# A change to a kernel

A Trainium2 kernel in Tile. Each change is traced through the code before it is run; then its result is given, and at the end why.

## The inputs

From the reference program:

~~~python
D_MODEL = 1024
BATCH = 1
SEQ = 2048
DEPTH = 1
DEC_BATCH = 1
DEC_SEQ = 32
PAST_LEN = 256
CHUNK = 64
BAND_CHUNKS = 8
A_WINDOW = BAND_CHUNKS * CHUNK
N_HEADS_A = 8
HEAD_DIM_A = 64
WIDTH_A = N_HEADS_A * HEAD_DIM_A
REL_CLIP = 256
N_HEADS_B = 4
KEY_DIM_B = 64
VAL_DIM_B = 128
WIDTH_BK = N_HEADS_B * KEY_DIM_B
WIDTH_BV = N_HEADS_B * VAL_DIM_B
GATE_RANK = 16
GATE_TAU = 16.0
GLA_BLOCK = 16
N_MEM = 256
N_HEADS_MEM = 4
HEAD_DIM_MEM = D_MODEL // N_HEADS_MEM
D_FF = -(-(8 * D_MODEL) // (3 * 256)) * 256
MIX_WIDTH = WIDTH_A + WIDTH_BV
IN_SIZES = (WIDTH_A, WIDTH_A, WIDTH_A, WIDTH_BK, WIDTH_BK, WIDTH_BV, GATE_RANK, WIDTH_BV)
IN_OFFSETS = tuple(int(v) for v in np.cumsum(IN_SIZES)[:-1])
IN_WIDTH = sum(IN_SIZES)
EPS = 1e-6
kernel_name = "hybrid_chunkband_gla_stream_step"
_drawn_inputs = setup_inputs
def setup_inputs(seed: int = 0) -> dict:
    key = jax.random.key(seed)
    ks = iter(jax.random.split(key, 40))
    nrm = lambda shape, scale: jax.random.normal(next(ks), shape, jnp.float32) * scale
    gain = lambda shape: 1.0 + nrm(shape, 0.05)
    a_keep = min(A_WINDOW, PAST_LEN)
    L = DEPTH
    return {
        "x_prompt": nrm((BATCH, SEQ, D_MODEL), 1.0),
        "x_sample": nrm((DEC_BATCH, DEC_SEQ, D_MODEL), 1.0),
        "mem_prompt": nrm((BATCH, N_MEM, D_MODEL), 1.0),
        "cache_a_k": nrm((L, DEC_BATCH, a_keep, N_HEADS_A, HEAD_DIM_A), 1.0),
        "cache_a_v": nrm((L, DEC_BATCH, a_keep, N_HEADS_A, HEAD_DIM_A), 1.0),
        "state_gla": nrm((L, DEC_BATCH, N_HEADS_B, KEY_DIM_B, VAL_DIM_B), 1.0),
        "cache_mem_k": nrm((L, DEC_BATCH, N_MEM, N_HEADS_MEM, HEAD_DIM_MEM), 1.0),
        "cache_mem_v": nrm((L, DEC_BATCH, N_MEM, N_HEADS_MEM, HEAD_DIM_MEM), 1.0),
        "g_pre_mix": gain((L, D_MODEL)),
        "w_in": nrm((L, D_MODEL, IN_WIDTH), D_MODEL ** -0.5),
        "rel_bias": nrm((L, N_HEADS_A, 2 * REL_CLIP + 1), 0.2),
        "w_alpha2": nrm((L, GATE_RANK, WIDTH_BK), GATE_RANK ** -0.5),
        "b_alpha": nrm((L, WIDTH_BK), 0.1),
        "g_gla_out": gain((L, WIDTH_BV)),
        "w_o": nrm((L, MIX_WIDTH, D_MODEL), MIX_WIDTH ** -0.5),
        "g_post_mix": gain((L, D_MODEL)),
        "g_pre_mem": gain((L, D_MODEL)),
        "g_mem": gain((L, D_MODEL)),
        "w_mq": nrm((L, D_MODEL, D_MODEL), D_MODEL ** -0.5),
        "w_mk": nrm((L, D_MODEL, D_MODEL), D_MODEL ** -0.5),
        "w_mv": nrm((L, D_MODEL, D_MODEL), D_MODEL ** -0.5),
        "w_mo": nrm((L, D_MODEL, D_MODEL), D_MODEL ** -0.5),
        "g_post_mem": gain((L, D_MODEL)),
        "g_pre_ffn": gain((L, D_MODEL)),
        "w_ffn_gate": nrm((L, D_MODEL, D_FF), D_MODEL ** -0.5),
        "w_ffn_up": nrm((L, D_MODEL, D_FF), D_MODEL ** -0.5),
        "w_ffn_down": nrm((L, D_FF, D_MODEL), D_FF ** -0.5),
        "g_post_ffn": gain((L, D_MODEL)),
    }
def setup_inputs(seed=0):
    import zlib
    import numpy as np
    out = dict(_drawn_inputs(seed))
    spreads = {}
    factors = {}
    for name, (base, spread) in spreads.items():
        noise = np.random.default_rng([zlib.crc32(name.encode()), seed]).standard_normal(out[name].shape)
        drawn = base * np.exp(spread * noise) if base else spread * noise
        out[name] = __import__('jax').numpy.asarray(drawn.astype(out[name].dtype))
    for name, factor in factors.items():
        out[name] = (out[name] * factor).astype(out[name].dtype)
    return out
~~~

## The kernel

This version passes the check below. Parts that the changes do not touch are left out, as marked.

~~~python
from contextlib import contextmanager, ExitStack
from functools import partial
from random import Random
from heapq import heapify, heappop, heappush
import concourse.bass as bass
import concourse.tile as tile
from concourse import mybir
from concourse._compat import with_exitstack
F32 = mybir.dt.float32
F32R = mybir.dt.float32r
AF = mybir.ActivationFunctionType
ALU = mybir.AluOpType
AX = mybir.AxisListType
PSUM = bass.MemoryType.PSUM
SBUF = bass.MemoryType.SB
DRAM = bass.MemoryType.DRAM
P = 128
# ... lines 18 to 20 left out
TS = 32
T = TP + TS
HA = 8
HB = 4
# ... lines 25 to 40 left out
class Order:
# ... lines 42 to 56 left out
    def whole(self):
        at = len(self.block.bb.instructions)
        yield
        self.wholes.append((at, len(self.block.bb.instructions)))
    @contextmanager
    def shifted(self, by):
        at = len(self.block.bb.instructions)
# ... lines 64 to 130 left out
    def _cells(ap):
        shape = list(ap.tensor.shape)
# ... lines 133 to 139 left out
        row = 1
        for s in shape[1:]:
            row *= s
        runs = [ap.offset % row]
# ... lines 144 to 170 left out
        self.mode, self.link, self.back_link, last_pe = [], [], [], None
        self.tiles = []
# ... lines 173 to 184 left out
        for at, ins in enumerate(traced):
# ... lines 186 to 267 left out
        same = [x for x in heap if self.mode[x[1]] == mode]
# ... lines 269 to 311 left out
        wanted, mode, since = None, None, {}
# ... lines 313 to 414 left out
    def queue(self):
# ... lines 416 to 420 left out
        for turn in range(self.PASSES + self.DRAWS + 1):
# ... lines 422 to 429 left out
            whole = max(fin)
# ... lines 431 to 449 left out
def encoder_step(ctx, tc, ins, outs):
    nc = tc.nc
    ACT, DVE, POOL, SP = nc.scalar, nc.vector, nc.gpsimd, nc.sync
    PE = nc.tensor
# ... lines 454 to 457 left out
    issue_order = Order(tc)
# ... lines 459 to 461 left out
    with tc.high_priority(offset=2 * PRI):
# ... lines 463 to 476 left out
        (lo_eng or DVE).tensor_tensor(out=lo, in0=src, in1=hi.bitcast(F32), op=ALU.subtract)
    def split_own(m, on_pool):
        ACT.copy(m[:, 0], m[:, 1].bitcast(F32))
        (POOL if on_pool else DVE).tensor_tensor(out=m[:, 1], in0=m[:, 1].bitcast(F32), in1=m[:, 0].bitcast(F32), op=ALU.subtract)
# ... lines 481 to 484 left out
    def norm_fm(pool, pspool, xs, n, name, tag="dense", direct=False):
# ... lines 486 to 492 left out
        acc = pool.tile([P, n], F32, tag="nacc", name=name + "_acc")
# ... lines 494 to 511 left out
        with tc.high_priority(offset=PRI):
# ... lines 513 to 529 left out
        for (lh, ll), (rh, rl) in parts:
# ... lines 531 to 570 left out
    HK = KT // 2
# ... lines 572 to 574 left out
    def add(eng, out, a, b):
        eng.tensor_tensor(out=out, in0=a, in1=b, op=ALU.add)
# ... lines 577 to 606 left out
        with tc.high_priority(offset=2 * PRI):
# ... lines 608 to 610 left out
    with ExitStack() as ph:
# ... lines 612 to 618 left out
        kp = pool("pk", 1)
        px = pool("ppx", 3, space=PSUM)
        py = pool("ppy", 3, space=PSUM)
        pt = pool("ppt", 2, space=PSUM)
        with tc.high_priority(offset=3 * PRI):
# ... lines 624 to 649 left out
                    rst[c] = nrm.tile([P, 400], F32, tag="rs", name=f"xr{b}_{c}")[:, :h]
# ... lines 651 to 727 left out
        def weights_tm(col, low, name, tail):
            W = 264 if low else 256
# ... lines 730 to 763 left out
        def fm_unit(b, ops, col, name):
# ... lines 765 to 773 left out
            X = px.tile([P, 512], F32, tag="px", name=name + "_X")[:, :h]
            Y = py.tile([P, 512], F32, tag="py", name=name + "_Y")[:, :h]
            Z = py.tile([P, 512], F32, tag="py", name=name + "_Z")[:, :h]
# ... lines 777 to 791 left out
        def tm_unit(b, ops, tail, col, low, dst, name):
            s, h = PB[b]
            W = 264 if low else 256
            nt = h // P
            st = [stage(f"{name}_st{c}")[:, : nt * 2 * W].rearrange("p (t a m) -> p t a m", t=nt, a=2) for c in range(2)]
            bank = lambda p_, tag, nm: [p_.tile([P, 512], F32, tag=tag, name=f"{name}_{nm}{t}")[:, :W] for t in range(nt)]
            def seven():
# ... lines 799 to 804 left out
                X, Y = bank(px, "px", "X"), bank(py, "py", "Y")
# ... lines 806 to 825 left out
                Z = bank(py, "py", "Z")
# ... lines 827 to 837 left out
            def eight():
                w = {}
                with tc.high_priority(offset=PRI):
                    for kh in range(2):
                        for kq in range(2):
                            r = wtile(f"{name}_r{kh}{kq}")[:, : 4 * W].rearrange("p (k a m) -> p k a m", k=2, a=2)
                            SP.dma_start(r, ins["w_tma" if low else "w_tmb"][kq, kh].rearrange("p (k a m) -> p k a m", k=2, a=2))
                            for a in range(2):
                                w[a, kh, kq] = wsplit(r[:, :, a], f"{name}_s{kh}{kq}{a}")
                for c in range(2):
                    banks = [bank(px, "px", f"X{c}"), bank(py, "py", f"Y{c}")]
                    for kh in range(2):
                        for t in range(nt):
                            for a in range(2):
                                mm3(banks[a][t], [((ops[kh, c][0][:, k, t * P : t * P + P], ops[kh, c][1][:, k, t * P : t * P + P]), tuple(x[:, k % 2] for x in w[a, kh, k // 2])) for k in range(HK)], kh == 0, kh == 1)
                    for t in range(nt):
                        for a in range(2):
                            out(ACT.mul, st[c][:, t, a], banks[a][t], r0[:, c, h + t : h + t + 1])
            T = seven() if b else eight()
            lt = kp.tile([16, 800], F32, tag="lt", name=name + "_low") if low else None
# ... lines 858 to 871 left out
            if tail is not None:
                sl = cpp.tile([P, 800], F32, tag="cp", name=name + "_tail")[:32, : 2 * W].rearrange("p (a m) -> p a m", a=2)
                for a in range(2):
                    ACT.copy(sl[:, a], T[a][:32, :W])
# ... lines 876 to 881 left out
            if low:
                lh, ll = (cpp.tile([P, 800], F32R, tag="cp", name=f"{name}_low{i}")[:16, : 2 * h] for i in range(2))
                split(lh, ll, lt[:, : 2 * h])
                for i, part in enumerate((lh, lh, ll)):
                    SP.dma_start(glow[b][16 * i : 16 * i + 16], part.bitcast(F32))
        def queries(b, ops, u):
            st = fm_unit(b, ops, u * 256, f"wqa{b}_{u}")
            n = st.shape[2]
            hi = stage(f"qh{b}_{u}", F32R)[:, : 2 * n].rearrange("p (a n) -> p a n", a=2)
            lo = stage(f"ql{b}_{u}", F32R)[:, : 2 * n].rearrange("p (a n) -> p a n", a=2)
            for a in range(2):
                c = 2 * u + a
                ACT.mul(hi[:, a], st[:, a], -0.125)
                DVE.scalar_tensor_tensor(out=lo[:, a], in0=st[:, a], scalar=-0.125, in1=hi[:, a].bitcast(F32), op0=ALU.mult, op1=ALU.subtract)
                for e in range(2):
                    own = slice(e * 64, e * 64 + 64)
# ... lines 898 to 900 left out
        def keys(b, ops, u):
            st = fm_unit(b, ops, 512 + u * 256, f"wka{b}_{u}")
            n = st.shape[2]
            hi = stage(f"kh{b}_{u}", F32R)[:, : 2 * n].rearrange("p (a n) -> p a n", a=2)
            lo = stage(f"kl{b}_{u}", F32R)[:, : 2 * n].rearrange("p (a n) -> p a n", a=2)
            for a in range(2):
                c = 2 * u + a
                split(hi[:, a], lo[:, a], st[:, a])
                for e in range(2):
                    own, oth = slice(e * 64, e * 64 + 64), slice(64 - e * 64, 128 - e * 64)
# ... lines 911 to 920 left out
        def gates(b, ops, u):
            st = fm_unit(b, ops, 2576 + u * 256, f"wr{b}_{u}")
            for a in range(2):
# ... lines 924 to 928 left out
                DVE.scalar_tensor_tensor(out=st[:, a], in0=st[:, a], scalar=ggla[:, c : c + 1], in1=sg, op0=ALU.mult, op1=ALU.mult)
                SP.dma_start(sgd[b][c * P : (c + 1) * P, :], st[:, a])
        def bias_rows():
# ... lines 932 to 936 left out
            DVE.tensor_scalar(out=rb[:, 1], in0=rb[:, 0], scalar1=rb[:, 0, 0:1], scalar2=-1.0, op0=ALU.subtract, op1=ALU.mult)
            SP.dma_start(biasd, rb[:, 1])
        def bias_copies(h):
            row = biasd[h : h + 1, 256:]
            SP.dma_start(turned_rows[h], bass.AP(tensor=row.tensor, offset=row.offset, ap=[[0, P], [1, 512]]))
        def mem_norm():
# ... lines 943 to 949 left out
            def scale():
# ... lines 951 to 956 left out
                for kh in range(2):
                    for kk in range(HK):
                        k = kh * HK + kk
                        DVE.scalar_tensor_tensor(out=raw[kh][:, kk], in0=raw[kh][:, kk], scalar=gains["g_mem"][:, k : k + 1], in1=r, op0=ALU.mult, op1=ALU.mult)
# ... lines 961 to 963 left out
        with tc.high_priority(offset=2 * PRI):
# ... lines 965 to 988 left out
    DVE.tensor_scalar(out=g16, in0=gains["g_pre_mem"], scalar1=0.0625, scalar2=None, op0=ALU.mult)
    wph = ctx.enter_context(ExitStack())
    wp = wph.enter_context(tc.tile_pool(name="wpool", bufs=4, **RW))
    with ExitStack() as ph:
# ... lines 993 to 998 left out
        kp = pool("ac", 1)
        up = pool("au", 4)
        PRT, RCP = 4, 1
        gp = pool("ag", 1)
        pb = pool("apb", 2, space=PSUM)
        pq = pool("apq", 2, space=PSUM)
        po_ = pool("apo", 1, space=PSUM)
        pm = pool("apm", 2, space=PSUM)
        pd = pool("apd", 1, space=PSUM)
        def xtile(name):
            return xp.tile([P, 1088], F32, tag="xw", name=name)
        def load_mov(src, n, name, order=range(KT), on_pool=True):
            mv = {}
            for k in order:
                mv[k] = mp.tile([P, 2, 544], F32R, tag="mov", name=f"{name}_{k}")
                SP.dma_start(mv[k][:, 1, :n].bitcast(F32), src[k * P : (k + 1) * P])
                split_own(mv[k][:, :, :n], on_pool)
            return mv
        def split_k(ks, kraw):
            for e in range(2):
                own, oth = slice(e * 64, e * 64 + 64), slice(64 - e * 64, 128 - e * 64)
# ... lines 1020 to 1036 stand in the diff
            ws = xp.tile([P, 1088], F32R, tag="xw", name="wal_s")
            split(ws[:17, :256], ws[:17, 256:512], wf[:17, :256])
            for r0, r1, e, at in ((0, 16, 0, 0), (0, 16, 1, 16), (0, 16, 0, 32), (16, 17, 0, 48), (16, 17, 1, 49)):
                SP.dma_start(wal[at : at + r1 - r0].bitcast(F32), ws[r0:r1, e * 256 : e * 256 + 256].bitcast(F32))
        near = kp.tile([P, HA, 384], F32, name="near")
        far = kp.tile([P, 256], F32, name="far")
        POOL.memset(far, 0.0)
        POOL.memset(far[64:128, 0:64], BIG)
        def near_bias(h):
            src = turned_rows[h][0:1, P - 1 :]
            SP.dma_start(near[:, h], bass.AP(tensor=src.tensor, offset=src.offset, ap=[[511, P], [1, 384]]))
            POOL.memset(near[0:64, h, 320:384], BIG)
        def soft_unit(halves, nq, ncol, total, name):
            sb = up.tile([P, 640], F32, tag="sb", name=name + "_sb")
            mn = up.tile([P, 4], F32, tag="mn", name=name + "_mn")
            c0 = 0
            for i, (ps, nb) in enumerate(halves):
                w = ps.shape[1]
                DVE.tensor_tensor_reduce(out=sb[:nq, c0 : c0 + w], in0=ps, in1=nb, scale=1.0, scalar=3.0e38 if i == 0 else mn[:nq, 3:4], op0=ALU.add, op1=ALU.min, accum_out=mn[:nq, 0:1] if i == len(halves) - 1 else mn[:nq, 3:4])
# ... lines 1056 to 1059 left out
        qbs = [kp.tile([P, 4, 256], F32R, name=f"qbuf{i}") for i in range(2)]
        for q in qbs:
            for e in range(2):
                POOL.memset(q[64 - e * 64 : 128 - e * 64, 2 + e].bitcast(F32), 0.0)
        def load_q(t, n, c, name):
# ... lines 1065 to 1068 left out
            for e in range(2):
                own = slice(e * 64, e * 64 + 64)
# ... lines 1071 to 1079 left out
        def inverse(sm, n, name):
            inv = up.tile([P, 2, 64], F32, tag="rec", name=name, bufs=3)
            v = sm[:n]
            ACT.activation(inv[:n], bass.AP(tensor=v.tensor, offset=v.offset, ap=[v.ap[0], [1, 2], [0, 64]]), AF.Ln)
            return inv
        def take(dst, po, invs, n):
# ... lines 1086 to 1090 left out
            DVE.tensor_tensor(out=dst, in0=po[:, :m], in1=rec[:, :m], op=ALU.mult)
# ... lines 1092 to 1103 left out
        def direct(k, src, c0):
            w = src.shape[-1]
# ... lines 1106 to 1108 left out
        def band_group(t0, c):
# ... lines 1110 to 1122 left out
            def unit(tt, e):
# ... lines 1124 to 1130 left out
                def first():
                    m = max(ncol - 384, 0)
                    halves = []
                    for lo, hi in ((0, m), (m, ncol)) if ncol > 512 else ((0, ncol),):
                        ps = pb.tile([P, 512], F32, tag="band", name=f"s{t}_{h}_{lo}")
                        scores(ps[:, : hi - lo], g["q"], g["ks"], e, tt * P, P, k0 + lo, hi - lo)
                        if lo < m:
                            halves.append((ps[:, :m], far[:, 256 - m :]))
                        if hi > m:
                            halves.append((ps[:, m - lo : hi - lo], near[:, h, 384 - (ncol - m) :]))
                    if e == 0:
                        g["sm", tt] = up.tile([P, 2], F32, tag="sums", name=f"sm{t}_{c}")
                    u["pr"] = soft_unit(halves, P, ncol, g["sm", tt][:, e : e + 1], f"u{t}_{h}")
# ... lines 1144 to 1148 left out
                def third():
                    if e and tt:
                        po = po_.tile([P, 512], F32, tag="po", name=f"po{t}_{c}")
                        with issue_order.whole():
# ... lines 1153 to 1164 left out
        def band_sample(c):
            NK = NMEM + TS
            bl, n0 = len(PB) - 1, TP - PB[-1][0]
            g = {}
            def load():
                g["q"] = load_q(TP, TS, c, f"sq_{c}")
# ... lines 1171 to 1174 left out
                SP.dma_start(ks[:, :, NMEM:NK].bitcast(F32), kad[bl][c][:, :, n0 : n0 + TS])
                v = g["v"] = lp.tile([P, 6, P], F32, tag="v", name=f"sv_{c}")
                SP.dma_start(v[:, 0:2], ins["cache_a_v"][0, 0].rearrange("(j p) h d -> p j (h d)", p=P)[:, :, c * P : (c + 1) * P])
                SP.dma_start(v[:TS, 2], vad[bl][n0 : n0 + TS, c * P : (c + 1) * P])
                g["osb"] = lp.tile([P, 256], F32, tag="osb", name=f"so_{c}", bufs=2)
            def unit(e):
                h = 2 * c + e
                u = {}
                def first():
                    ps = pb.tile([P, 512], F32, tag="band", name=f"ss_{h}")
                    scores(ps[:TS, :NK], g["q"], g["ks"], e, 0, TS, 0, NK)
                    if e == 0:
                        g["sm"] = up.tile([P, 2], F32, tag="sums", name=f"ssm_{c}")
                    u["pr"] = soft_unit([(ps[:TS, :NK], near[:TS, h, :NK])], TS, NK, g["sm"][:, e : e + 1], f"su_{h}")
                    if e:
                        g["inv"] = inverse(g["sm"], TS, f"sinv_{c}")
                def second():
                    g["prt", e] = up.tile([P, 5, P], F32, tag="prt", bufs=PRT, name=f"sprt_{h}")
                    transposed(u["pr"], g["prt", e], [(0, P), (P, P), (2 * P, TS)], TS, f"spt_{h}")
                def third():
                    if e:
                        po = po_.tile([P, 512], F32, tag="po", name=f"spo_{c}")
                        values(po, g["v"], [g["prt", x] for x in range(2)], [P, P, TS], TS)
                        take(g["osb"][:, :TS], po, [g["inv"]], TS)
                        if c in last_mv:
                            direct(c, g["osb"][:, :TS], 512)
                        else:
                            SP.dma_start(od[-1][c * P : (c + 1) * P, 512:], g["osb"][:, :TS])
                return first, second, third
            return load, [unit(e) for e in range(2)]
        state = kp.tile([P, 2, 2, P], F32, name="gla_state")
        DVE.memset(state, 0.0)
        state_s = kp.tile([P, 2, 2, P], F32, name="gla_state_s")
# ... lines 1208 to 1210 left out
        def gla_tile(tk, n, st, name):
            (b, lo, hi, _), = pieces(PBLK, tk, tk + n)
            ga = gp.tile([P, P], F32R, tag="ga", name=name + "_ga", bufs=2)
            POOL.memset(ga.bitcast(F32), 1.0)
            SP.dma_start(ga[:48, :n].bitcast(F32), glow[b][:, lo:hi])
            kq = gp.tile([P, 2, 2, P], F32, tag="kq", name=name + "_kq", bufs=2)
            for f in range(2):
                SP.dma_start(kq[:, f, 0, :n], kbd[b][f][:, lo:hi])
                SP.dma_start(kq[:, f, 1, :n], qbd[b][f][:, lo:hi])
            v = gp.tile([P, 512], F32, tag="gv", name=name + "_v", bufs=2)
            SP.dma_start(v[:n], vbd[b][lo:hi])
            sg = gp.tile([P, 4, P], F32, tag="sg", name=name + "_sg", bufs=2)
            SP.dma_start(sg[:, :, :n], sgd[b][:, lo:hi].rearrange("(c p) n -> p c n", p=P))
            (b, lo, hi_, _), = pieces(BLK, tk, tk + n)
            yield
            zps = pm.tile([P, 512], F32, tag="gla", name=name + "_z")
            PE.matmul(zps[:n, :256], lhsT=ga[:, :n], rhs=wal, start=True, stop=True)
            la = gp.tile([P, 2, 256], F32, tag="la", name=name + "_la")
            laR = gp.tile([P, 2, 256], F32R, tag="laR", name=name + "_laR")
            DVE.tensor_scalar(out=la[:n, 0], in0=zps[:n, :256], scalar1=0.0, scalar2=None, op0=ALU.min)
            DVE.scalar_tensor_tensor(out=la[:n, 1], in0=la[:n, 0], scalar=2.0, in1=zps[:n, :256], op0=ALU.mult, op1=ALU.subtract)
# ... lines 1232 to 1234 left out
            if n == P:
                for e, (own, oth) in enumerate(((slice(0, 64), slice(64, 128)), (slice(64, 128), slice(0, 64)))):
# ... lines 1237 to 1240 left out
            yield
            i_suf = 8 if n == P else 2
            l0 = 1 if n == P else 3
            Ws, cqs = [], []
            dec = gp.tile([P, 2], F32, tag="dec", name=name + "_dec", bufs=2)
            for f in range(2):
                W = gp.tile([P, 9, P], F32, tag="W", name=f"{name}_W{f}", bufs=2)
                for i in range(2 if n == P else 1):
                    eps_ = pm.tile([P, 512], F32, tag="gla", name=f"{name}_e{f}{i}")
                    if n == P:
                        ev = eps_.rearrange("p (a b) -> p a b", a=8)
                        PE.matmul(ev, lhsT=laR[:, i, f * P : (f + 1) * P], rhs=tall[:, i], start=True, stop=True)
                        ACT.activation(W[:, i : i + 8, 64 * i : 64 * i + 64], ev, AF.Exp, scale=1.0 / 16.0)
                        if i:
                            yield
                    else:
                        ev = eps_[:, : 8 * n].rearrange("p (a b) -> p a b", a=8)
                        for e in range(2):
                            PE.matmul(ev, lhsT=laR[:n, e, f * P : (f + 1) * P], rhs=tall[:n, 0, :, :n], start=e == 0, stop=e == 1)
                        ACT.activation(W[:, 0:8, :n], ev, AF.Exp, scale=1.0 / 16.0)
                if n == P:
                    POOL.tensor_copy(dec[:, f : f + 1], W[:, 1, P - 1 : P])
                for l in range(l0, 8):
                    h = 64 >> (l - 1)
                    k0 = kq[:, f, 0, :]
                    both = bass.AP(tensor=k0.tensor, offset=k0.offset, ap=[k0.ap[0], [P + h, 2], [2 * h, n // (2 * h)], [1, h]])
                    wl = W[:, l, :n].rearrange("p (b s i) -> p s b i", s=2, i=h)
                    POOL.tensor_tensor(out=wl, in0=wl, in1=both, op=ALU.mult)
                cq = gp.tile([P, P], F32, tag="cq", name=f"{name}_cq{f}", bufs=4)
                if n == P:
                    POOL.tensor_tensor(out=cq[:, :64], in0=W[:, 0, :64], in1=kq[:, f, 1, :64], op=ALU.mult)
                    ACT.mul(cq[:, 64:], W[:, 1, 64:], W[:, 0, 63:64])
                    POOL.tensor_tensor(out=W[:, 8, 64:], in0=W[:, 8, 64:], in1=kq[:, f, 0, 64:], op=ALU.mult)
                    ACT.mul(W[:, 8, :64], W[:, 1, :64], dec[:, f : f + 1])
                    POOL.tensor_tensor(out=dec[:, f : f + 1], in0=dec[:, f : f + 1], in1=W[:, 0, 63:64], op=ALU.mult)
                else:
                    POOL.tensor_tensor(out=cq[:, :n], in0=W[:, 0, :n], in1=kq[:, f, 1, :n], op=ALU.mult)
                    POOL.tensor_tensor(out=W[:, i_suf, :n], in0=W[:, i_suf, :n], in1=kq[:, f, 0, :n], op=ALU.mult)
                    POOL.tensor_copy(dec[:, f : f + 1], W[:, 0, n - 1 : n])
# ... lines 1280 to 1317 stand in the diff
            kd = gp.tile([P, 2, P], F32, tag="kd", name=f"{name}_kd")
            ACT.copy(kd[:n], tps[:n, 0:2])
            yield
            ops_ = pm.tile([P, 4, P], F32, tag="gla", name=f"{name}_o")
# ... lines 1322 to 1328 stand in the diff
            DVE.tensor_reduce(out=sm[:n, 0:4], in_=ob[:n], axis=AX.X, op=ALU.add)
            ACT.activation(sm[:n, 4:8], sm[:n, 0:4], AF.Ln, bias=eps_t[:n], scale=1.0 / P)
            ACT.activation(sm[:n, 4:8], sm[:n, 4:8], AF.Exp, scale=-0.5)
            for h in range(4):
                DVE.tensor_scalar(out=ob[:n, h], in0=ops_[:n, h], scalar1=sm[:n, 4 + h : 5 + h], scalar2=None, op0=ALU.mult)
            yield
            sts = pm.tile([P, 2, P], F32, tag="gla", name=f"{name}_st")
            for f in range(2):
                for e in range(2):
                    h = 2 * f + e
                    rs = slice(e * 64, e * 64 + 64)
                    PE.matmul(sts[rs, f, :], lhsT=kd[:n, f, rs], rhs=v[:n, h * P : (h + 1) * P], start=True, stop=True)
            for f in range(2):
                for e in range(2):
                    rs = slice(e * 64, e * 64 + 64)
                    DVE.scalar_tensor_tensor(out=st[rs, f, e, :], in0=st[rs, f, e, :], scalar=dec[rs, f : f + 1], in1=sts[rs, f, :], op0=ALU.mult, op1=ALU.add)
            yield
            tts = pm.tile([P, 4, P], F32, tag="gla", name=name + "_tt")
            for h in range(4):
                PE.transpose(tts[:, h, :n], ob[:n, h], ident[:n, :n])
            DVE.tensor_tensor(out=sg[:, :, :n], in0=tts[:, :, :n], in1=sg[:, :, :n], op=ALU.mult)
# ... lines 1350 to 1358 left out
        def mm3_steps(ps, parts, size=8):
            seq = [x for (lh, ll), (rh, rl) in parts for x in ((lh, rh), (lh, rl), (ll, rh))]
            for i, (a, b) in enumerate(seq):
                PE.matmul(ps, lhsT=a, rhs=b, start=i == 0, stop=i == len(seq) - 1)
                if i % size == size - 1 and i < len(seq) - 1:
                    yield
        def out_proj(b):
# ... lines 1366 to 1383 left out
            def square(k, name):
                if k == 0:
                    ACT.activation(accs[0][:, 0], ys[0], AF.Square)
                else:
                    sq = sp.tile([P, 544], F32, tag="st", name=f"{name}_{b}_{k}")[:, :n]
                    ACT.activation(sq, ys[k], AF.Square)
                    add(DVE if b == NB - 1 else POOL, accs[0][:, 0], accs[0][:, 0], sq)
            def rstd(name):
                acc, c0 = accs[0], 0
                for ci, cn in enumerate(chunks):
                    ps = (pd if b == NB - 1 else pm).tile([P, 512], F32, tag="dense" if b == NB - 1 else "gla", name=f"{name}_{b}_ps{ci}")
                    PE.matmul(ps[:, :cn], lhsT=ones, rhs=acc[:, 0, c0 : c0 + cn], start=True, stop=True)
                    ACT.activation(acc[:, 1, c0 : c0 + cn], ps[:, :cn], AF.Ln, bias=eps_t, scale=1.0 / D)
                    c0 += cn
                ACT.activation(acc[:, 1], acc[:, 1], AF.Exp, scale=-0.5)
            def chunk_last(m, ci, w):
                c0, cn = (0, 256) if ci == 0 else (256, n - 256)
                ps = (pm if ci else pb).tile([P, 512], F32, tag="gla" if ci else "band", name=f"wops{b}_{m}_{ci}")
# ... lines 1402 to 1414 left out
            def tile_m(m):
                w = load_w(wp, ins["w_o"][0], m * P, P, f"wo{b}_{m}")
                c0 = 0
                for ci, cn in enumerate(chunks):
                    ps = pd.tile([P, 512], F32, tag="dense", name=f"wops{b}_{m}_{ci}")
                    yield from mm3_steps(ps[:, :cn], [(w[k], (mv[k][:, 0, c0 : c0 + cn], mv[k][:, 1, c0 : c0 + cn])) for k in order], 8 if len(chunks) == 1 else 12)
                    (ACT.copy if m % 2 else DVE.tensor_copy)(ys[m][:, c0 : c0 + cn], ps[:, :cn])
                    c0 += cn
                    if ci < len(chunks) - 1:
                        yield
                square(m, "sqa")
            def resid(j):
                acc = accs[0]
                for k in (2 * j, 2 * j + 1):
                    xr = sp.tile([P, 544], F32, tag="hr", name=f"x0r{b}_{k}")[:, :n]
                    SP.dma_start(xr, xt_in[k * P : (k + 1) * P, s : s + n])
                    DVE.scalar_tensor_tensor(out=ys[k], in0=ys[k], scalar=gains["g_post_mix"][:, k : k + 1], in1=acc[:, 1], op0=ALU.mult, op1=ALU.mult)
                    add(DVE if b == NB - 1 else POOL, ys[k], ys[k], xr)
                    SP.dma_start(x1d[b][k * P : (k + 1) * P, :], ys[k])
                    square(k, "sqb")
            def token_rstd():
                acc = accs[0]
                t0, nt = s // P, min(n, 512) // P
                ps = (pd if b == NB - 1 else pm).tile([P, 512], F32, tag="dense" if b == NB - 1 else "gla", name=f"rt_{b}")
                for i in range(nt):
                    PE.matmul(ps[:, i : i + 1], lhsT=acc[:, 0, i * P : (i + 1) * P], rhs=ones[:, 0:1], start=True, stop=True)
                if n > 512:
                    for h in range(4):
                        PE.matmul(ps[h * TS : (h + 1) * TS, nt : nt + 1], lhsT=acc[:, 0, 512:n], rhs=ones[:, 0:1], start=True, stop=True, skip_group_check=True)
# ... lines 1444 to 1448 left out
        def mem_kv():
# ... lines 1450 to 1456 left out
            def side(src, dram, dst, m):
# ... lines 1458 to 1460 left out
                yield from mm3_steps(ps[:, :NMEM], [(w[k], (mv[k][:, 0, :NMEM], mv[k][:, 1, :NMEM])) for k in range(KT)], 12)
# ... lines 1462 to 1466 left out
        def mem_ops():
# ... lines 1468 to 1475 left out
            def keep(dst, ps, name, i):
                f = sp.tile([P, 544], F32, tag="st", name=name)[:, :512]
                (ACT.copy if i else DVE.tensor_copy)(f, ps)
                SP.dma_start(dst, f.rearrange("p (i n) -> p i n", i=dst.shape[1]))
            def keys(h):
                k = head(mkd, h, f"mqk{h}")
                for c in range(2):
                    w = [piece("w_mq_t", 2 * h + j, c, f"wqt{h}_{c}_{j}") for j in range(2)]
                    for i in range(0, 4, 2):
# ... lines 1485 to 1489 left out
                        yield
            def values(h):
                v = head(mvd, h, f"mvo{h}")
                for c in range(2):
                    w = [piece("w_mo", 2 * h + j, c, f"wmo{h}_{c}_{j}") for j in range(2)]
                    for t in range(2):
# ... lines 1496 to 1499 left out
                        yield
            return [partial(keys, h) for h in range(4)], [partial(values, h) for h in range(4)]
        def steps(items):
            for it in items:
                r = it()
                if r is not None:
                    yield from r
# ... lines 1507 to 1523 left out
        tiles = [gla_tile(t * P, P, state, f"g{t}") for t in range(TP // P)]
# ... lines 1525 to 1546 left out
        with tc.high_priority(offset=PRI):
# ... lines 1548 to 1586 left out
    with ExitStack() as ph:
# ... lines 1588 to 1602 left out
        with ExitStack() as p1:
# ... lines 1604 to 1665 left out
                return sm.tile([P, NMEM], F32, tag="ss", name=name, bufs=2)
# ... lines 1667 to 1711 left out
            tiles, late = [], []
# ... lines 1713 to 1736 left out
        def mem_out(b):
# ... lines 1738 to 1753 left out
            def norm(name):
                r = np_.tile([P, 544], F32, tag="rs", name=f"{name}_{b}_r", bufs=1)[:, :n]
                if b >= BYTOK:
                    return norm_rows(name, r)
                acc = np_.tile([P, 544], F32, tag="nacc", name=f"{name}_{b}_acc")[:, :n]
# ... lines 1759 to 1813 left out
    with ExitStack() as ph:
# ... lines 1815 to 1820 left out
        gp = pool("cg", 4)
# ... lines 1822 to 1826 left out
        def stage(name):
            return gp.tile([P, HK, 348], F32, tag="stage", name=name)
# ... lines 1829 to 1874 left out
        def small(pool, tag, name, bufs):
            return pool.tile([P, 348], F32, tag=tag, name=name, bufs=bufs)
        QS = ((0, 1), (1, 1), (0, 0), (1, 0))
        with tc.high_priority(offset=PRI):
            ops = ffn_ops(0, ffn_raw(0))
        silu = []
        with ExitStack() as gs:
# ... lines 1882 to 1886 left out
            def unit(w, m, n, name, dst):
                X, Y, Z = (pd.tile([P, 512], F32, tag="dense", name=f"{name}_{c}")[:, :n] for c in "XYZ")
# ... lines 1889 to 1903 left out
            def gate_up(b, g):
# ... lines 1905 to 1907 left out
                X = unit(unit_w(ins["w_ffn_gate"][0], g, f"wg{b}_{g}", 0), ops, n, f"pg{b}_{g}", sg)
# ... lines 1909 to 1946 left out
        def down_w(i, m):
            row = []
            with tc.high_priority(offset=PRI):
                for c, (g0, g1) in enumerate(GC):
# ... lines 1951 to 1966 left out
                    if turn[0] % 13 == 12:
                        w = mps[6].tile([P, 2, HK, P], F32R, tag="mov", name=f"wd{i}_{m}_{g0}_s")
                    else:
                        w = wtile(turn[0] % 13 % 2, f"wd{i}_{m}_{g0}_s")
# ... lines 1971 to 1975 left out
        def down_u(i, b):
            row = []
            n = CF[b][1]
            with tc.high_priority(offset=PRI):
# ... lines 1980 to 1987 left out
        def square(ci, b, x):
            n = CF[b][1]
            if (ci, b) not in ssqs:
                ssqs[ci, b] = small(sp, "cp", f"ssq{b}_{ci}", 4)[:, :n] if b == LB else ssum[:, 2 * ci + b, :n]
                sqn[ci, b] = 0
                ACT.activation(ssqs[ci, b], x, AF.Square)
            else:
                sqn[ci, b] += 1
                sq = small(sp, "sg", f"sq{b}_{ci}_{sqn[ci, b]}", SGB)[:, :n]
# ... lines 1997 to 2009 left out
        def finish(ci, b, a):
# ... lines 2011 to 2016 left out
            for k in range(KT):
                DVE.scalar_tensor_tensor(out=a[k], in0=a[k], scalar=gains["g_post_ffn"][:, k : k + 1], in1=r, op0=ALU.mult, op1=ALU.mult)
                add(POOL, a[k], a[k], xr[:, k, :n])
# ... lines 2020 to 2034 left out
        def finish_rows(a, xts):
# ... lines 2036 to 2040 left out
            r = small(sp, "cp", "rl", 4)
# ... lines 2042 to 2050 left out
            for i, (t, tn, dst) in enumerate(rw):
                for hh in range(2):
                    xv = xts[i][:tn, hh * 4 : hh * 4 + 4]
                    DVE.scalar_tensor_tensor(out=xv, in0=pst[i, hh][:tn], scalar=r[:tn, i : i + 1], in1=xv, op0=ALU.mult, op1=ALU.add)
                SP.dma_start(outs["y_l"][dst : dst + tn, :].rearrange("t (a b) -> t a b", a=KT), xts[i][:tn])
        slots = {}
        def slot(tag, b, name=None):
            t = gp.tile([P, HK, 348], F32, tag="stage", name=f"y{tag}{b}") if tag == "T" else xa.tile([P, HK, 348], F32, tag="A" if tag == "C" else tag, name=name or f"y{tag}{b}", bufs=3)
# ... lines 2059 to 2106 left out
                    finish(1, b, [slots["B", b][:, k] for k in range(HK)] + [slots["C", b][:, k] for k in range(HK)])
                elif i == 6:
                    a = [slots["d0", b][:, k] for k in range(HK)] + [T_[:, k] for k in range(HK)]
                    if b < LB:
                        finish(0, b, a)
                    else:
                        finish_rows(a, xts)
    issue_order.queue()
_INS = ["cache_a_v", "state_gla", "cache_mem_v",
        "g_pre_mix", "w_alpha2", "b_alpha", "g_gla_out", "w_o", "g_post_mix", "g_pre_mem", "g_mem",
        "w_mq", "w_mk", "w_mv", "w_mo", "g_post_mem", "g_pre_ffn", "w_ffn_gate", "w_ffn_up", "g_post_ffn"]
TL = 346
FM_COLS = (0, 256, 512, 768, 1536, 1792, 2576, 2832)
_OUTS = [("y_t", (D, T - TL)), ("y_l", (TL, D)), ("ak_t", (512, 544)), ("av_t", (544, 512)),
         ("gla_p", (1, 1, 4, 64, 128)), ("mk_t", (D, NMEM)), ("mv_t", (D, NMEM)),
         ("gla_s", (1, 1, 4, 64, 128))]
# ... lines 2123 to 2129 stand in the diff
        h = 64 >> l
        mid = (c // (2 * h)) * (2 * h) + h
# ... lines 2132 to 2146 stand in the diff
    import concourse.tile as _tile
    from concourse import mybir as _mybir
    from concourse.bass_utils import run_bass_kernel_spmd as _run
    nc = _bacc.Bacc("TRN2", target_bir_lowering=False, num_devices=1)
    arrays, ins, outs = {}, {}, {}
    host = {name: _np.ascontiguousarray(inputs[name]) for name in _INS}
    rows = lambda a, n: _np.ascontiguousarray(_np.asarray(a).reshape(n, -1).T)
    host["x_t"] = _np.ascontiguousarray(_np.concatenate([_np.asarray(inputs["x_prompt"])[0], _np.asarray(inputs["x_sample"])[0]]).T)
    host["mem_t"] = rows(inputs["mem_prompt"], NMEM)
    host["cache_k_t"] = rows(inputs["cache_a_k"], NMEM)
    host["cache_mk_t"] = rows(inputs["cache_mem_k"], NMEM)
    w_in = _np.asarray(inputs["w_in"])[0]
    split4 = lambda a, k, m: a.reshape(-1, k, P, 2, m).transpose(0, 2, 1, 3, 4).reshape(-1, P, 2 * k * m)
    host["w_fm"] = _np.ascontiguousarray(_np.stack([split4(w_in[:, c : c + 256], 4, 128) for c in FM_COLS]))
    va, gl = w_in[:, 1024:1536], w_in[:, 2560:2576]
    halves = lambda a, k, m: split4(a, k, m).reshape(2, 2, P, -1).transpose(1, 0, 2, 3)
    host["w_tma"] = _np.ascontiguousarray(halves(_np.concatenate([va[:, :256], gl, va[:, 256:]], axis=1), 2, 264))
    host["w_tmb"] = _np.ascontiguousarray(halves(w_in[:, 2048:2560], 2, 256))
    host["w_mq_t"] = _np.ascontiguousarray(_np.asarray(inputs["w_mq"]).transpose(0, 2, 1))
    host["w_dn"] = _np.ascontiguousarray(_np.asarray(inputs["w_ffn_down"])[0].reshape(NF // 2, 2, P, KT, P).transpose(1, 3, 2, 0, 4).reshape(2, KT, P, NF // 2 * P))
    host["rel_rev"] = _np.ascontiguousarray(_np.asarray(inputs["rel_bias"])[0, :, ::-1])
    host.update(_constants(_np))
    for name, a in host.items():
        arrays[f"in_{name}_dram"] = a
        ins[name] = nc.dram_tensor(f"in_{name}_dram", a.shape, _mybir.dt.from_np(a.dtype), kind="ExternalInput").ap()
    for i, (name, shape) in enumerate(_OUTS):
        outs[name] = nc.dram_tensor(f"out_{i}_dram", shape, F32, kind="ExternalOutput").ap()
# ... lines 2174 to 2178 left out
    ak = _np.ascontiguousarray(o["ak_t"].T).reshape(1, 1, 544, HA, 64)
    av = o["av_t"].reshape(1, 1, 544, HA, 64)
    return (y[None, :TP], y[None, TP:], ak[:, :, :512], av[:, :, :512], o["gla_p"], _np.ascontiguousarray(o["mk_t"].T).reshape(1, 1, NMEM, 4, 256),
            _np.ascontiguousarray(o["mv_t"].T).reshape(1, 1, NMEM, 4, 256), ak[:, :, 512:], av[:, :, 512:], o["gla_s"])
~~~

## The check

Each version is built for the chip and then run in the instruction-level simulator with its race detector on. The run must end, and the outputs must be finite and agree with the reference within bounds. A version can fail by a data race, a semaphore race, a deadlock, NaN or inf, wrong values, a read of memory that it has not written, or a refusal by the build. The simulator fills memory that was never written with NaN and refuses most reads of bytes that still belong to an earlier tile. Tile gives a tile its slot at its first write; tiles of one tag take their slots in the order in which the code first writes them, while other ready work may be reordered; a deadlock over slots is found when the kernel is built. The race detector takes semaphore waits and drains, with what follows from them, as order. Queue order serves between TensorE's matmuls and transposes, except in the row-tile case below; on another engine it does not order a compute instruction's write after an earlier compute instruction's read, whatever the distance. It also counts as data races, when nothing orders them, two engines on one PSUM bank and 32-partition quadrant, reads included; two matmuls from different row tiles of one tiling mode into one bank and quadrant; and two Pool instructions in which different Q7 cores both read or both write the same 16 partitions, the cores being counted from each operand's start partition. A wait on an engine's compute instruction covers its earlier compute instructions. Most reads of SBUF or PSUM bytes last written under another tensor's name are refused, padding included.

## Change 1, to the kernel above

~~~diff
--- before.py
+++ after.py
@@ -1020,17 +1020,20 @@
                 ACT.copy(ks[own, e], kraw[own])
                 DVE.tensor_tensor(out=ks[oth, e], in0=kraw[own], in1=ks[own, e].bitcast(F32), op=ALU.subtract)
         tall = kp.tile([P, 2, 8, 64], F32R, name="tall")
-        gmask = kp.tile([P, 7, 64], F32, name="gmask")
-        at_p = [kp.tile([P, P], F32, name=f"at{h}") for h in range(HB)]
-        for h in range(HB):
-            POOL.memset(at_p[h][64:128, 0:64], 0.0)
+        gmask = kp.tile([P, 448], F32, name="gmask")
+        at_p = kp.tile([P, HB, P], F32, name="at")
+        POOL.memset(at_p[64:128, :, 0:64], 0.0)
+        pick = kp.tile([P, 2], F32, name="pick")
+        POOL.memset(pick, 0.0)
+        for e in range(2):
+            POOL.memset(pick[e * 64 : e * 64 + 64, e : e + 1], 1.0)
         wal = kp.tile([P, 256], F32R, name="wal")
         POOL.memset(wal.bitcast(F32), 0.0)
         def gla_consts():
             tall_f = xtile("tall_f0")
             SP.dma_start(tall_f[:, : 8 * P], ins["c_tall"])
             DVE.tensor_copy(tall, tall_f[:, : 8 * P].rearrange("p (e a b) -> p e a b", e=2, a=8))
-            SP.dma_start(gmask.rearrange("p a b -> p (a b)"), ins["c_mask"])
+            SP.dma_start(gmask, ins["c_mask"])
             wf = xtile("wal_f")
             SP.dma_start(wf[:16, :256], ins["w_alpha2"][0])
             SP.dma_start(wf[16:17, :256], ins["b_alpha"])
@@ -1280,38 +1283,59 @@
                 Ws.append(W)
                 cqs.append(cq)
                 yield
-            for f in range(2):
-                W = Ws[f]
-                hs = [(2 * f + e, slice(e * 64, e * 64 + 64), pm.tile([P, 8, 64], F32, tag="gla", name=f"{name}_s{2 * f + e}")) for e in range(2)]
-                if n == P:
-                    with issue_order.whole():
-                        for h, rs, sps in hs:
-                            PE.matmul(sps[0:64, 7, :], lhsT=W[rs, 1, 0:64], rhs=W[rs, 1, 64:128], start=True, stop=True)
-                        for li in range(7):
-                            for bk in (slice(0, 64), slice(64, 128)):
-                                for h, rs, sps in hs:
-                                    lh, rh = (W[rs, 2 + li, bk], W[rs, 2 + li, bk]) if li < 6 else (kq[rs, f, 0, bk], kq[rs, f, 1, bk])
-                                    PE.matmul(sps[bk, li, :], lhsT=lh, rhs=rh, start=True, stop=True)
-                else:
+            twice = lambda v: bass.AP(tensor=v.tensor, offset=v.offset, ap=[v.ap[0], [0, 2], v.ap[1]])
+            halves = [slice(0, 64), slice(64, 128)]
+            sps = {}
+            def score(f):
+                W, s3 = Ws[f], sps[f][:, :448].rearrange("p (e c) -> p e c", e=2)
+                PE.matmul(sps[f][:, 448:450], lhsT=kq[:, f, 0], rhs=pick, start=True, stop=True)
+                for j, bk in enumerate(halves):
+                    for e, rs in enumerate(halves):
+                        PE.matmul(s3[bk, e, 192:224], lhsT=W[rs, 1, 0:64], rhs=W[rs, 1, 64 + 32 * j : 96 + 32 * j], start=True, stop=True)
+                for li in range(6):
+                    for bk in halves:
+                        for e, rs in enumerate(halves):
+                            late = W[rs, 2 + li, bk].rearrange("p (b s i) -> p s b i", s=2, i=32 >> li)[:, 1]
+                            PE.matmul(s3[bk, e, li * 32 : li * 32 + 32], lhsT=W[rs, 2 + li, bk], rhs=late, start=True, stop=True)
+            def gather(f):
+                s3, at2 = sps[f][:, :448].rearrange("p (e c) -> p e c", e=2), at_p[:, 2 * f : 2 * f + 2]
+                for j, bk in enumerate(halves):
+                    DVE.tensor_copy(at2[0:64, :, 64 + 32 * j : 96 + 32 * j], s3[bk, :, 192:224])
+                ms = gp.tile([P, 2, 192], F32, tag="ms", name=f"{name}_ms{f}")
+                DVE.tensor_tensor(out=ms, in0=s3[:, :, 0:192], in1=twice(gmask[:, 0:192]), op=ALU.mult)
+                acc = gp.tile([P, 2, 64], F32, tag="acc", name=f"{name}_acc{f}")
+                d = sps[f][:, 448:450]
+                DVE.tensor_tensor(out=acc, in0=twice(gmask[:, 192:256]), in1=bass.AP(tensor=d.tensor, offset=d.offset, ap=[d.ap[0], [1, 2], [0, 64]]), op=ALU.mult)
+                for li in range(6):
+                    h = 32 >> li
+                    av = acc.rearrange("p e (b s i) -> p e s b i", s=2, i=h)[:, :, 1]
+                    add(POOL, av, av, ms[:, :, li * 32 : li * 32 + 32].rearrange("p e (b i) -> p e b i", i=h))
+                for bk in halves:
+                    POOL.tensor_copy(at2[bk, :, bk], acc[bk])
+            if n == P:
+                for f in range(2):
+                    POOL.tensor_tensor(out=kq[:, f, 0], in0=kq[:, f, 0], in1=kq[:, f, 1], op=ALU.mult)
+                for f in range(2):
+                    sps[f] = pm.tile([P, 512], F32, tag="gla", name=f"{name}_s{f}")
+                with issue_order.whole():
+                    for f in range(2):
+                        score(f)
+                for f in range(2):
+                    gather(f)
+                    yield
+            else:
+                for f in range(2):
+                    W = Ws[f]
+                    ss = pm.tile([P, 2, 256], F32, tag="gla", name=f"{name}_s{f}")
                     for li in range(6):
-                        for h, rs, sps in hs:
+                        for e, rs in enumerate(halves):
                             lh, rh = (W[rs, 3 + li, :n], W[rs, 3 + li, :n]) if li < 5 else (kq[rs, f, 0, :n], kq[rs, f, 1, :n])
-                            PE.matmul(sps[:n, li, :n], lhsT=lh, rhs=rh, start=True, stop=True)
-                for h, rs, sps in hs:
-                    ms = gp.tile([P, 7, 64], F32, tag="ms", name=f"{name}_ms{h}")
-                    at = at_p[h]
-                    if n == P:
-                        DVE.tensor_copy(at[0:64, 64:128], sps[0:64, 7, :])
-                        DVE.tensor_tensor(out=ms, in0=sps[:, 0:7, :], in1=gmask, op=ALU.mult)
-                        add(POOL, ms[:, 0:3], ms[:, 0:3], ms[:, 3:6])
-                        add(POOL, ms[:, 0], ms[:, 0], ms[:, 1])
-                        add(POOL, ms[:, 2], ms[:, 2], ms[:, 6])
-                        for bk in (slice(0, 64), slice(64, 128)):
-                            add(POOL, at[bk, bk], ms[bk, 0], ms[bk, 2])
-                    else:
-                        DVE.tensor_tensor(out=ms[:n, 0:6, :n], in0=sps[:n, 0:6, :n], in1=gmask[:n, 1:7, :n], op=ALU.mult)
-                        DVE.tensor_reduce(out=at[:n, :n], in_=ms[:n, 0:6, :n].rearrange("p a b -> p b a"), axis=AX.X, op=ALU.add)
-                yield
+                            PE.matmul(ss[:n, e, li * n : li * n + n], lhsT=lh, rhs=rh, start=True, stop=True)
+                    ms = gp.tile([P, 2, 192], F32, tag="ms", name=f"{name}_ms{f}")
+                    DVE.tensor_tensor(out=ms[:n], in0=ss[:n, :, 0:192], in1=twice(gmask[:n, 256:448]), op=ALU.mult)
+                    for e in range(2):
+                        DVE.tensor_reduce(out=at_p[:n, 2 * f + e, :n], in_=ms[:n, e].rearrange("p (a b) -> p b a", a=6), axis=AX.X, op=ALU.add)
+                    yield
             tps = pm.tile([P, 2, P], F32, tag="gla", name=f"{name}_t")
             for f in range(2):
                 PE.transpose(tps[:n, f, :], Ws[f][:, i_suf, :n], ident)
@@ -1322,7 +1346,7 @@
             for f in range(2):
                 PE.matmul(ops_[:n, 2 * f : 2 * f + 2], lhsT=cqs[f][:, :n], rhs=st[:, f], start=True, stop=False)
                 for h in (2 * f, 2 * f + 1):
-                    PE.matmul(ops_[:n, h], lhsT=at_p[h][:n, :n], rhs=v[:n, h * P : (h + 1) * P], start=False, stop=h % 2 == 1)
+                    PE.matmul(ops_[:n, h], lhsT=at_p[:n, h, :n], rhs=v[:n, h * P : (h + 1) * P], start=False, stop=h % 2 == 1)
             ob = gp.tile([P, 4, P], F32, tag="ob", name=name + "_ob")
             sm = gp.tile([P, 8], F32, tag="sm", name=name + "_sm")
             ACT.activation(ob[:n], ops_[:n], AF.Square)
@@ -2123,7 +2147,9 @@
 def _constants(np):
     i = np.arange(P)
     tall = np.zeros((P, 9, P), np.float32)
-    mask = np.zeros((P, 7, 64), np.float32)
+    mask = np.zeros((P, 448), np.float32)
+    small = mask[:TS, 256:].reshape(TS, 6, TS)
+    j = np.arange(P)[:, None] % 64
     u = i[:, None]
     c = i[None, :]
     for l in range(7):
@@ -2132,15 +2158,19 @@
         second = c >= mid
         tall[:, l + 1, :] = np.where(second, (u >= mid) & (u <= c), (u > c) & (u < mid))
         if l:
-            j, q = u % 64, c[:, :64]
-            mask[:, l - 1, :] = (j // (2 * h) == q // (2 * h)) & (j % (2 * h) < h) & (q % (2 * h) >= h)
-    mask[:, 6, :] = i[:, None] % 64 == i[None, :64]
+            q = c[:, :32]
+            mask[:, 32 * l - 32 : 32 * l] = (j // (2 * h) == q // h) & (j % (2 * h) < h)
+        if l > 1:
+            k, q = u[:TS], c[:, :TS]
+            small[:, l - 2] = (k // (2 * h) == q // (2 * h)) & (k % (2 * h) < h) & (q % (2 * h) >= h)
+    mask[:, 192:256] = j == c[:, :64]
+    small[:, 5] = u[:TS] == c[:, :TS]
     tall[:, 0, :] = u <= c
     tall[:, 8, :] = u > c
     tall = np.stack([tall[a : a + 64, i : i + 8, a : a + 64] for a, i in ((0, 0), (64, 1))], axis=1)
     tall = np.concatenate([tall, tall], axis=0)
     return {"c_ident": np.eye(P, dtype=np.float32),
-            "c_tall": np.ascontiguousarray(tall).reshape(P, -1), "c_mask": mask.reshape(P, -1)}
+            "c_tall": np.ascontiguousarray(tall).reshape(P, -1), "c_mask": mask}
 def kernel(**inputs):
     import numpy as _np
     import concourse.bacc as _bacc
~~~

### Trace

1. The hunks, in order.
- Hunk 1: `gmask` becomes [P, 448]; four `at_p[h]` tiles become one [P, 4, 128]; new `pick` [P, 2] with three Pool memsets.
- Hunk 2: the score section of `gla_tile`. Two PSUM tiles per f, one per head e (tag "gla", pool `pm`, 2 bufs), become one tile per f, `sps[f]` [P, 512] or `ss` [P, 2, 256], holding both heads. New `score`, `gather`, tile `acc`, reshaped `ms`, an in-place product into `kq[:, f, 0]`.
- Hunk 3: `at_p[h][:n, :n]` becomes `at_p[:n, h, :n]`.
- Hunk 4: the host mask becomes 448 columns: six 32-wide levels, a 64-wide diagonal, a 192-wide block for the sample tile.

2. Is `pick` written before its read, and are the memsets ordered? `POOL.memset(pick, 0.0)` covers all bytes; the two later memsets overlap it, so Tile tracks a write after write. The memsets of e=0 and e=1 touch partitions 0-63 and 64-127, disjoint. `at_p[64:128, :, 0:64]` is zeroed for all four heads, which is the region the old four memsets covered.

3. Which row tiles do the score matmuls use? The Trainium skill, page "TensorE: Matmul & The Clock Gate", states that the row of the tile position comes from the start partition of `lhsT` and `rhs` in SBUF and the column from the start partition of the output in PSUM. In `score`, `rs` is `slice(0, 64)` for e=0 and `slice(64, 128)` for e=1. So e=0 runs on row tile 0 and e=1 on row tile 64, both with K=64 and M=64, one tiling mode.

4. Where do they write? `sps[f]` is 512 fp32 per partition, 2048 bytes, exactly one bank. `s3` views columns 0:448 as e × 224. First loop, `PE.matmul(s3[bk, e, 192:224], lhsT=W[rs, 1, 0:64], ...)`:
- j=0, e=0: rows 0-63, output partitions 0-63, columns 192:224.
- j=0, e=1: rows 64-127, output partitions 0-63, columns 416:448.
- j=1, e=0 and e=1: the same columns on partitions 64-127.
Level loop, li=0, bk=0:64: e=0 columns 0:32, e=1 columns 224:256. li=3: 96:128 and 320:352. li=5, bk=64:128: 160:192 and 384:416. In every pair, two consecutive matmuls from different row tiles write the same bank and the same two quadrants.

5. How did the old code keep these apart? The removed line built `hs` with `pm.tile([P, 8, 64], F32, tag="gla", name=f"{name}_s{2 * f + e}")` for each e: 8 × 64 × 4 = 2048 bytes, one bank for each row tile. That separation is removed with the block.

6. Does anything order the pair now? The columns are disjoint (192:224 against 416:448), so no data dependency joins the two outputs. Both read `W` only. Their waits are on Pool and ScalarE writes of `W`, not on each other. `issue_order.whole()` as printed only records an instruction range with `self.wholes.append(...)`; the rest of `Order` is left out. The two matmuls have queue order on TensorE, and the check excludes queue order across row tiles. The Trainium skill, page "PSUM — Partial Sum Buffer", says different row tiles cannot access one bank at the same time, that software must synchronise them, and that such writes were measured to raise a collision error at four or more columns; here each writes 32. No printed line places a wait or drain between e=0 and e=1. This is a bank conflict on every schedule, first met at j=0 of `score(0)` in whichever full tile runs first.

7. The sample branch. `ss` is 2 × 256 × 4 = 2048 bytes, one bank. With n=32: li=0, e=0 reads rows 0-63 and writes partitions 0-31, columns 0:32; e=1 reads rows 64-127 and writes partitions 0-31, columns 256:288. li=5: 160:192 and 416:448. Same bank, quadrant 0, two row tiles back to back: the same conflict again.

8. Is the `pick` matmul legal? `lhsT=kq[:, f, 0]` is [128, 128] fp32, `rhs=pick` [128, 2] fp32, output columns 448:450, inside the bank. With n=128 all 128 columns of `kq` were loaded. The product into `kq[:, f, 0]` comes after the Pool reads of `both` and of `kq[:, f, 0, 64:]`, and the later code uses `Ws`, `cqs` and `kd`, not `kq`. The output is the per-token sum of k·q over each head's 64 rows, the old diagonal.

9. Do the written-bits spoil anything? Every score matmul has `start=True, stop=True`; each clears bits, not data, and overwrites its own columns. Nothing accumulates, so earlier columns stay readable.

10. Are the reads in `gather` covered? `s3[:, :, 0:192]` is written by six levels × two bk × two e; `s3[bk, :, 192:224]` by the first loop; 448:450 by the `pick` matmul. Columns 450:512 are never read. Each DVE instruction has one PSUM input and at most one SBUF input. `acc` is written whole by DVE before the Pool adds. `at_p` gets the top right block from the two copies (64:96, 96:128), the diagonal blocks from `POOL.tensor_copy(at2[bk, :, bk], acc[bk])`, the lower left from the memset. In the sample branch `at_p[:32, h, :32]` is written for h = 0..3 before hunk 3 reads it.

11. Access pattern depth. `av` has shape p, s removed, e, b, i: `"p e (b s i) -> p e s b i"` indexed `[:, :, 1]` leaves p, e, b, i, three free dims. For li=0, h=32, b=1; for li=5, h=1, b=32. `late` has shape [64, b, i] with b × i = 32, matching the 32 output columns. The `ms` view has the same e, b, i.

12. Does the mask match? l = li + 1, h = 64 >> l = 32 >> li. Compact column q belongs to block q // h; the row must lie in block j // (2h) and in its first half: that is the new expression. `small` is `mask[:32, 256:]` reshaped to (32, 6, 32); splitting the last contiguous axis of 192 yields a view, so the writes reach `mask`. Levels l = 2..6 fill slots 0..4, matching old `gmask[:, 1:6]`, and slot 5 is the diagonal.

13. Slots. `sps[0]` and `sps[1]` are both first written inside one `whole()`, two tiles of tag "gla" with 2 bufs; the removed code also held two there. Their readers in `gather` depend only on those matmuls and on `ms` and `acc`, whose earlier users finish independently. SBUF: `ms` shrinks from 1792 to 1536 bytes, `acc` adds 512, `pick` 8; growth is small.

14. Weighing. Shapes, coverage, masks and slot counts close. The one open fault is steps 4 to 7: both heads now share a single PSUM bank while their matmuls come from row tiles 0 and 64 with only queue order between them. It holds on every schedule. The forecast is a data race, reported as a PSUM bank conflict between the e=0 and e=1 matmuls of `score`.

Verdict before the run: it fails with a data race (chance of passing: 5 in 100).

### Result

The version failed with a data race.

~~~text
PsumBankConflict: PSUM bank conflict (core 0): PE WRITE(g0_s0_6249) and the earlier PE WRITE(g0_s0_6249) both use PSUM bank 6, partitions 0-31, and nothing orders them: the earlier instruction is PE instruction #3810 and engine PE is only synchronized with PE instructions through #3778. PSUM collision: two Tensor Engine matmuls from different row tiles (stationary operands at SBUF partitions 0 and 64, tiling mode 64x64) write the same PSUM bank quadrant (partitions 0-63 and 0-63) without ordering. The PE array runs different row tiles of one tiling mode concurrently; on trn2 this is NRT error 1004 (PSUM_COLLISION) at 4 or more fp32 columns per matmul and silently wrong sums at 1-2 columns.
Prior Instruction I-6252 :  PE Matmult out=[dt.float32@g0_s0_6249_set+192:[[512, 64], [1, 32]]] in=[dt.float32@g0_W0_6132_set+192:[[1152, 64], [1, 32]], dt.float32@g0_W0_6132_set+128:[[1152, 64], [1, 64]]] start_tensor_calc=True stop_tensor_calc=True tile_size=(64, 64) tile_position=(0, 0) 
Current Instruction I-6253 :  PE Matmult out=[dt.float32@g0_s0_6249_set+416:[[512, 64], [1, 32]]] in=[dt.float32@g0_W0_6132_set+73920:[[1152, 64], [1, 32]], dt.float32@g0_W0_6132_set+73856:[[1152, 64], [1, 64]]] start_tensor_calc=True stop_tensor_calc=True tile_size=(64, 64) tile_position=(64, 0) 
~~~

## Trying a fix

Steps 4 to 6 found it: I-6252 and I-6253, PE writes at columns 192 and 416 of `g0_s0_6249`, bank 6, row tiles 0 and 64. Step 7's `ss` repeats it. The repair gives each row tile e its own bank, packing both f there, within two `pm` slots.

~~~diff
--- before.py
+++ after.py
@@ -1288,22 +1288,21 @@
             sps = {}
             def score(f):
-                W, s3 = Ws[f], sps[f][:, :448].rearrange("p (e c) -> p e c", e=2)
-                PE.matmul(sps[f][:, 448:450], lhsT=kq[:, f, 0], rhs=pick, start=True, stop=True)
+                W, s3 = Ws[f], [sps[e][:, f * 224 : f * 224 + 224] for e in range(2)]
                 for j, bk in enumerate(halves):
                     for e, rs in enumerate(halves):
-                        PE.matmul(s3[bk, e, 192:224], lhsT=W[rs, 1, 0:64], rhs=W[rs, 1, 64 + 32 * j : 96 + 32 * j], start=True, stop=True)
+                        PE.matmul(s3[e][bk, 192:224], lhsT=W[rs, 1, 0:64], rhs=W[rs, 1, 64 + 32 * j : 96 + 32 * j], start=True, stop=True)
                 for li in range(6):
                     for bk in halves:
                         for e, rs in enumerate(halves):
                             late = W[rs, 2 + li, bk].rearrange("p (b s i) -> p s b i", s=2, i=32 >> li)[:, 1]
-                            PE.matmul(s3[bk, e, li * 32 : li * 32 + 32], lhsT=W[rs, 2 + li, bk], rhs=late, start=True, stop=True)
-            def gather(f):
-                s3, at2 = sps[f][:, :448].rearrange("p (e c) -> p e c", e=2), at_p[:, 2 * f : 2 * f + 2]
+                            PE.matmul(s3[e][bk, li * 32 : li * 32 + 32], lhsT=W[rs, 2 + li, bk], rhs=late, start=True, stop=True)
+            def gather(e):
+                s3, at2 = sps[e][:, :448].rearrange("p (f c) -> p f c", f=2), at_p.rearrange("p (f e) c -> p e f c", e=2)[:, e]
                 for j, bk in enumerate(halves):
                     DVE.tensor_copy(at2[0:64, :, 64 + 32 * j : 96 + 32 * j], s3[bk, :, 192:224])
-                ms = gp.tile([P, 2, 192], F32, tag="ms", name=f"{name}_ms{f}")
+                ms = gp.tile([P, 2, 192], F32, tag="ms", name=f"{name}_ms{e}")
                 DVE.tensor_tensor(out=ms, in0=s3[:, :, 0:192], in1=twice(gmask[:, 0:192]), op=ALU.mult)
-                acc = gp.tile([P, 2, 64], F32, tag="acc", name=f"{name}_acc{f}")
-                d = sps[f][:, 448:450]
+                acc = gp.tile([P, 2, 64], F32, tag="acc", name=f"{name}_acc{e}")
+                d = sps[e][:, 448:450]
                 DVE.tensor_tensor(out=acc, in0=twice(gmask[:, 192:256]), in1=bass.AP(tensor=d.tensor, offset=d.offset, ap=[d.ap[0], [1, 2], [0, 64]]), op=ALU.mult)
                 for li in range(6):
@@ -1316,24 +1315,28 @@
                 for f in range(2):
                     POOL.tensor_tensor(out=kq[:, f, 0], in0=kq[:, f, 0], in1=kq[:, f, 1], op=ALU.mult)
-                for f in range(2):
-                    sps[f] = pm.tile([P, 512], F32, tag="gla", name=f"{name}_s{f}")
+                for e in range(2):
+                    sps[e] = pm.tile([P, 512], F32, tag="gla", name=f"{name}_s{e}")
                 with issue_order.whole():
+                    for e in range(2):
+                        for f in range(2):
+                            PE.matmul(sps[e][:, 448 + f : 449 + f], lhsT=kq[:, f, 0], rhs=pick[:, e : e + 1], start=True, stop=True)
                     for f in range(2):
                         score(f)
-                for f in range(2):
-                    gather(f)
+                for e in range(2):
+                    gather(e)
                     yield
             else:
+                ss = [pm.tile([P, 2, 256], F32, tag="gla", name=f"{name}_s{e}") for e in range(2)]
                 for f in range(2):
                     W = Ws[f]
-                    ss = pm.tile([P, 2, 256], F32, tag="gla", name=f"{name}_s{f}")
                     for li in range(6):
                         for e, rs in enumerate(halves):
                             lh, rh = (W[rs, 3 + li, :n], W[rs, 3 + li, :n]) if li < 5 else (kq[rs, f, 0, :n], kq[rs, f, 1, :n])
-                            PE.matmul(ss[:n, e, li * n : li * n + n], lhsT=lh, rhs=rh, start=True, stop=True)
-                    ms = gp.tile([P, 2, 192], F32, tag="ms", name=f"{name}_ms{f}")
-                    DVE.tensor_tensor(out=ms[:n], in0=ss[:n, :, 0:192], in1=twice(gmask[:n, 256:448]), op=ALU.mult)
-                    for e in range(2):
-                        DVE.tensor_reduce(out=at_p[:n, 2 * f + e, :n], in_=ms[:n, e].rearrange("p (a b) -> p b a", a=6), axis=AX.X, op=ALU.add)
+                            PE.matmul(ss[e][:n, f, li * n : li * n + n], lhsT=lh, rhs=rh, start=True, stop=True)
+                for e in range(2):
+                    ms = gp.tile([P, 2, 192], F32, tag="ms", name=f"{name}_ms{e}")
+                    DVE.tensor_tensor(out=ms[:n], in0=ss[e][:n, :, 0:192], in1=twice(gmask[:n, 256:448]), op=ALU.mult)
+                    for f in range(2):
+                        DVE.tensor_reduce(out=at_p[:n, 2 * f + e, :n], in_=ms[:n, f].rearrange("p (a b) -> p b a", a=6), axis=AX.X, op=ALU.add)
                     yield
             tps = pm.tile([P, 2, P], F32, tag="gla", name=f"{name}_t")
~~~

Every 64-row matmul of head parity e now lands in bank e, so no bank sees both row tiles, in either branch. The `pick` products use all 128 rows, another tiling mode. Still two `gla` tiles are live, and heads 2f+e are regrouped consistently. Remaining risk: the strided `at_p` view, or a Pool or value fault that the conflict hid. Chance of passing: 77 in 100.

The patched version passed the check.

The pass confirms that separate banks for the two row tiles end the conflict; the patched version was not run on a chip. The patch cures the fault and keeps the packing. It gives up an overlap: the first `gather` now also waits for the f=1 matmuls in its bank. The `pick` products become four one-column matmuls. The `ss` hunk was not tested alone.

## Why change 1 failed

Matmuls of one tiling mode from different row tiles may not write one PSUM bank and quadrant at once, disjoint columns or not; the message and the Trainium skill, "PSUM — Partial Sum Buffer", agree. At 32 columns a chip would raise the collision error. Before the change the same interleaved pairs were protected by one `pm.tile` per e in `hs`, so each row tile had its own bank.

The trace in hindsight. Steps 4 to 6 decided it. One clause of step 13 is too strong: the readers in `gather` do not depend only on the matmuls, `ms` and `acc`, since the `DVE.tensor_copy` calls, which read the PSUM tile, write `at_p` and so also follow an earlier tile's matmuls that read it. The same holds for `POOL.tensor_copy`, the last user of `acc`. This did not bear on the failure.

Step 6 noted that the rest of `Order` is left out; the message settles that nothing ordered the pair. Step 7's conflict in `ss` was not reached, and the patched version does not keep it. Step 13 rested on left-out scheduling code; the build accepted the slots. The masks and the Pool adds stand in the patched version, and `pick` is kept but read one column at a time; its values agreed in the simulator.

To carry over. When PSUM score tiles are merged into one bank, list each matmul's operand start partition and output quadrants. Matmuls of one tiling mode from different row tiles may not write one bank and quadrant without an order between them beyond queue order, even on disjoint columns; separate banks cured it here.
